# A change to a kernel

A Trainium2 kernel in raw Bass. Each change is traced through the code before it is run; then its result is given, and at the end why.

## The inputs

From the reference program:

~~~python
D_MODEL = 1024
BATCH = 1
SEQ = 128
DEPTH = 2
DEC_BATCH = 1
DEC_SEQ = 256
PAST_LEN = 128
GRID_W = 64
HEAD_DIM = 64
DIFF_HEADS = 4
GQA_HEADS = 8
GQA_KV_HEADS = 2
GQA_GROUP = GQA_HEADS // GQA_KV_HEADS
DIFF_WIDTH = DIFF_HEADS * 2 * HEAD_DIM
GQA_WIDTH = GQA_HEADS * HEAD_DIM
KV_WIDTH = GQA_KV_HEADS * HEAD_DIM
MIX_WIDTH = DIFF_WIDTH + GQA_WIDTH
IN_COLS = 3 * DIFF_WIDTH + GQA_WIDTH + 2 * KV_WIDTH
IN_SPLITS = (DIFF_WIDTH, 2 * DIFF_WIDTH, 3 * DIFF_WIDTH,
             3 * DIFF_WIDTH + GQA_WIDTH, 3 * DIFF_WIDTH + GQA_WIDTH + KV_WIDTH)
D_FF = 2816
N_EXPERTS = 8
TOP_K = 2
N_DENSE = (DEPTH + 1) // 2
N_MOE = DEPTH // 2
Q_BLOCK = 128
ROPE_THETA = 10000.0
EPS = 1e-6
DEEPNORM_ALPHA = (2 * DEPTH) ** 0.25
DEEPNORM_BETA = (8 * DEPTH) ** -0.25
kernel_name = "hybrid_diffusion_diffattn_gqa_moe_step"
~~~

The reference program's inputs, by name, type and shape:

~~~text
x_prompt: float32 [1, 128, 1024]
x_sample: float32 [1, 256, 1024]
cache_a_k: float32 [1, 2, 128, 4, 2, 64]
cache_a_v: float32 [1, 2, 128, 4, 128]
cache_b_k: float32 [1, 2, 128, 2, 64]
cache_b_v: float32 [1, 2, 128, 2, 64]
c: float32 [1, 1024]
c_ctx: float32 [1024]
w_ada: float32 [2, 1024, 6144]
b_ada: float32 [2, 6144]
w_in: float32 [2, 1024, 2304]
w_out: float32 [2, 1024, 1024]
diff_lambda: float32 [2, 4, 64]
diff_subln: float32 [2, 128]
qk_norm_gain: float32 [2, 2, 64]
ln_gain: float32 [2, 2, 1024]
ln_bias: float32 [2, 2, 1024]
w_ffn_gate: float32 [1, 1024, 2816]
w_ffn_up: float32 [1, 1024, 2816]
w_ffn_down: float32 [1, 2816, 1024]
w_router: float32 [1, 1024, 8]
w_moe_gate: float32 [1, 8, 1024, 2816]
w_moe_up: float32 [1, 8, 1024, 2816]
w_moe_down: float32 [1, 8, 2816, 1024]
~~~

## The kernel

This version passes the check below. Parts that the changes do not touch are left out, as marked.

~~~python
import math
from contextlib import ExitStack
import numpy as np
import concourse.bass as bass
from concourse import mybir
F32 = mybir.dt.float32
F32R = mybir.dt.float32r
I32 = mybir.dt.int32
ALU = mybir.AluOpType
ACT = mybir.ActivationFunctionType
AX = mybir.AxisListType.X
P = 128
D = 1024
KD = D // P
DEPTH = 2
NT = 3
HD = 64
DH, GH, GKV = 4, 8, 2
# ... lines 19 to 24 left out
FC = 256
NCH = F // FC
NE = 8
GRID_W = 64
EPS = 1e-6
ALPHA = (2 * DEPTH) ** 0.25
# ... lines 31 to 33 left out
GU_SLOTS = 3
D_SLOTS = 3
# ... lines 36 to 42 left out
C_ID, C_UP, C_ONES = 0, 128, 256
C_COS, C_SIN = 384, 512
C_SEL = 640
C_PIECE = 896
C_LOW = 920
# ... lines 48 to 53 left out
C_ORDER = C_LEVEL + 11
C_END = C_ORDER + 3 * 8
SLOTS_PADDED = 1152
FS = 512
NSUPER = 6
RING = 11
GRANULES = 33
# ... lines 61 to 65 left out
STEPS = 33
HELD = 4
TABLE = 10
T_KIND, T_BASE, T_REST, T_PART, T_ROW, T_EVEN, T_ODD = [TABLE * k for k in range(7)]
# ... lines 70 to 75 stand in the diff
    return [(GRANULES * turn + 6 * sc, sc, (turn + sc) % 2 if sc < NSUPER - 1 else turn)
            for turn in range(2) for sc in range(NSUPER)]
def blocks_of(groups, tail, partner):
    out = [(0, P * g, 2 * g, 0) for g in range(groups)]
    if tail:
        out.append((tail, P * groups, 2 * groups, 0))
    if partner:
        out.append((partner, WIDEST, 2 * groups + (tail > 0), 1))
    return out
def steps_of(blocks, paired):
    out = []
    for n, (at, sc, role) in enumerate(supers_of(paired)):
        mine = [b for b, block in enumerate(blocks) if block[3] == role]
        full = [b for b in mine if blocks[b][0] == 0]
# ... lines 90 to 97 stand in the diff
def gu_granule(at, sc, kc):
    return (at + kc // 2, kc % 2) if sc < NSUPER - 1 else (at + kc // 4, kc % 4)
def d_granule(at, sc, f):
    return at + (4 + f // 2 if sc < NSUPER - 1 else 2), f % 2
def granule_of(pos):
    sc, q = divmod(pos, 6)
    kind = "gu" if q < (4 if sc < NSUPER - 1 else 2) else "d"
# ... lines 105 to 110 left out
def step_shape(sc, kind):
    last = sc == NSUPER - 1
    if kind == 0:
        return P, FC
    if kind == 2:
        return P, P if last else FC
    return 64 if last else P, P
SINGLES = [(0, 1, 0), (0, 2, 0), (1, 0, 0), (1, 1, 0), (1, 2, 0), (2, 0, 0), (2, 1, 0), (2, 2, 0), (3, 0, 0)]
VARIANTS = SINGLES + [(groups, tail, partner) for groups in (1, 2) for tail in range(3) for partner in (1, 2)]
def shape_constants():
# ... lines 121 to 131 left out
    pos = np.arange(2 * P)
# ... lines 133 to 158 left out
def build(nc, x_prompt, x_sample, cache_a_k, cache_a_v, cache_b_k, cache_b_v, c, c_ctx, w_ada,
# ... lines 160 to 163 left out
    with ctx:
        def sb(name, shape, dt=F32):
            return ctx.enter_context(nc.sbuf_tensor(name, shape, dt))
        def sb_two(name, shape):
            with nc.sbuf_tensor(name, shape, F32) as values:
                pass
            return values, sb(name + "_parts", shape, F32R)
        def sem(name):
# ... lines 172 to 178 stand in the diff
        qkv = qkv_flat[:, 0:NT * COLS].rearrange("p (i d) -> p i d", i=NT)
        scratch, scratch_parts = sb_two("scratch", [P, KD * SLOTS_PADDED])
        cache_a = sb("cache_a", [P, 2, DW])
        small = sb("small", [P, 1152])
# ... lines 183 to 194 stand in the diff
        lam_exp = sb("lam_exp", [P, 2])
        neg_lam = sb("neg_lam", [P, 1])
        subln = small[:, 896:1024]
        qk_gain = small[:, 1024:1152].rearrange("p (a d) -> p a d", a=2)
# ... lines 199 to 207 left out
        mv = sb("mv", [P, 2])
        mv_end = sb("mv_end", [P, NT, 2])
        shift = sb("shift", [P, NT])
        w_rt = sb("w_rt", [P, KD, NE])
# ... lines 212 to 218 stand in the diff
        gates = sb("gates", [P, NT, NE])
        gsum = sb("gsum", [P, NT])
        slot_of = sb("slot_of", [P, NT, NE])
        where = sb("where", [P, NT, 2])
# ... lines 223 to 232 left out
        row_gate = sb("row_gate", [P, 2, NT])
        row_at = sb("row_at", [P, 2, NT], I32)
        wanted = sb("wanted", [P, 2, NE])
        ahead_of = sb("ahead_of", [P, 2, NE])
        counted = sb("counted", [P, 4])
        alone = sb("alone", [P, 2, NE])
# ... lines 239 to 245 stand in the diff
        proj_w_hi = d_ring_parts
        out_w_hi = scratch_parts[:, 0:2048]
        proj_in_hi = scratch_parts[:, 5632:8704].rearrange("p (k t) -> p k t", k=KD)
        pT = scratch[:, 7168:8704].rearrange("p (s c k) -> p s c k", s=2, c=2)
        hT_all = scratch[:, :].rearrange("p (k t) -> p k t", k=KD)
        hid_e = cst[:, C_IOTA:C_IOTA + 512].rearrange("p (s f) -> p s f", s=2)
        hidT_e = cst[:, C_COS:C_COS + 512].rearrange("p (s f) -> p s f", s=2)
# ... lines 253 to 256 left out
        hidT_lo = scratch_parts[:, 8064:8576].rearrange("p (s f t) -> p s f t", s=2, f=2)
        o_flat = o[:, :, :].rearrange("p i d -> p (i d)")
        ffn_in_hi = o_parts[:, :, :].rearrange("p i d -> p (i d)").rearrange("p (k t) -> p k t", k=KD)
# ... lines 260 to 266 stand in the diff
        pick_first = hT[:, :, :].rearrange("p k t -> p (k t)")[:, 0:NT * HALF_SLOTS].rearrange("p (i t) -> p i t", i=NT)
        mixed_end = hT[:, :, :].rearrange("p k t -> p (k t)")[:, 0:D]
        turned = small[:, 0:4 * NE * NE].rearrange("p (n a e) -> p n a e", n=4, a=NE)
        compared = small[:, 4 * NE * NE:6 * NE * NE].rearrange("p (n a e) -> p n a e", n=2, a=NE)
        in_turn = small[:, 6 * NE * NE:7 * NE * NE].rearrange("p (a e) -> p a e", a=NE)
        before = small[:, 7 * NE * NE:8 * NE * NE].rearrange("p (a e) -> p a e", a=NE)
        rope_a = o_flat[:, 0:512]
        rope_b = o_flat[:, 512:1024]
# ... lines 275 to 280 stand in the diff
        late_rows = y_sb
        y_rows = nc.dram_tensor("y_rows", (ROWS_MAX + 4 * P, D), F32, kind="Internal").ap()
        ps = ctx.enter_context(nc.psum_tensor("ps", [P, 8, 512], F32))
        ident = cst[:, C_ID:C_ID + P]
# ... lines 285 to 289 left out
        gu_landed = [sem(f"gu_landed{k}") for k in range(GU_SLOTS)]
        d_landed = [sem(f"d_landed{k}") for k in range(D_SLOTS)]
# ... lines 292 to 323 left out
        gu_mm = sem("gu_mm")
# ... lines 325 to 327 left out
        hidT_copied = sem("hidT_copied")
        hidT_rest = sem("hidT_rest")
# ... lines 330 to 350 left out
        gather_mm = sem("gather_mm")
        gather_act = sem("gather_act")
        gather_dve = sem("gather_dve")
        slots_cleared = sem("slots_cleared")
        ring_landed = [sem(f"ring_landed{k}") for k in range(RING)]
        gu_freed = sem("gu_freed")
        d_freed = sem("d_freed")
        hTg_act = sem("hTg_act")
        hTg_dve = sem("hTg_dve")
        hTg_rest_act = sem("hTg_rest_act")
        hTg_rest_dve = sem("hTg_rest_dve")
        y_mm = sem("y_mm")
# ... lines 363 to 368 stand in the diff
        early_landed = [sem(f"early_landed{i}") for i in range(NT)]
        late_landed = [sem(f"late_landed{i}") for i in range(NT)]
        shift_ready = sem("shift_ready")
# ... lines 372 to 379 left out
        DENSE = NT * NCH
# ... lines 381 to 396 left out
        gu_value, used = [], [0] * GU_SLOTS
# ... lines 398 to 433 left out
        def expert_loop(eng, at_top, run):
            on = [eng.engine]
            name = f"experts_{eng.engine.name}"
            count = nc.alloc_registers(f"{name}_t", engines=on)
            nc.regs_mov(count, 0)
            nc.br(f"{name}_top", engines=on)
            ahead = []
            last = len(VARIANTS) - 1
# ... lines 442 to 472 left out
        def _(sp):
# ... lines 474 to 509 left out
            def freed(t, pos):
                kind, _, _, k = granule_of(pos)
# ... lines 512 to 539 left out
            for i in range(NT):
                sp.wait_ge(out_ready[i], 1)
                dst = y_prompt[0] if i == 0 else y_sample[0][P * (i - 1):P * i, :]
# ... lines 543 to 545 left out
        def _(pool):
# ... lines 547 to 565 left out
            def load_ln(l, which):
                dst = ln_rows(2 * l + which)
                pool.dma_start(dst[0], ln_gain[l, which].partition_broadcast(P)).then_inc(ln_loaded, 16)
                pool.dma_start(dst[1], ln_bias[l, which].partition_broadcast(P)).then_inc(ln_loaded, 16)
            pool.memset(cond[:, :, :], 0.0).then_inc(pads_cleared, 1)
            pool.memset(bada[:, :], 0.0).then_inc(pads_cleared, 1)
# ... lines 572 to 574 left out
            pool.dma_start(bada[0:12, :], b_ada[0].rearrange("(j n) -> j n", n=512)).then_inc(bada_loaded, 16)
            pool.dma_start(cst[:, :], consts).then_inc(first_loaded, 16)
# ... lines 577 to 579 left out
            for l in range(DEPTH):
# ... lines 581 to 601 left out
                if l == 0:
                    pool.wait_ge(ada_mm, 12)
                    pool.dma_start(bada[0:12, :], b_ada[1].rearrange("(j n) -> j n", n=512)).then_inc(bada_loaded, 16)
# ... lines 605 to 607 left out
                else:
                    pool.wait_ge(gather_mm, 16)
                if l == 0:
                    rstds(3, 1)
# ... lines 612 to 623 stand in the diff
                pool.tensor_tensor(rstd[:, i:i + 1], var_in[:, i:i + 1], neg_half[:, i:i + 1],
                                   ALU.pow).then_inc(rstd_ready, 1)
                if i == 0:
                    pool.wait_ge(ln_loaded, 128)
# ... lines 628 to 633 left out
        def _(act):
            def copy_ada_row(l, j):
                a = 12 * l + j
                act.wait_ge(ada_mm, a + 1)
                if j >= 10:
                    dst = gate2_rows[:, j - 10, :]
                    if l:
                        act.wait_ge(ada_expanded, 16)
                else:
                    dst = ada_row[:, :]
                    if a:
                        act.wait_ge(ada_expanded, 16 * l + ada_expands_before(j))
                act.activation(dst, ps[:, piece_bank(l, j), :], ACT.Copy).then_inc(ada_row_copied, 1)
            def split_proj_weight(l, h):
                k, value, _, hi = proj_half(l, h)
# ... lines 649 to 658 left out
                act.activation(hi, value, ACT.Copy).then_inc(weight_hi, 1)
            def split_ffn_weight(q):
                ch, part = divmod(q, 3)
                value, _, hi = ffn_part(q)
                if part < 2:
                    k = dense_gu + ch
                    act.wait_ge(gu_landed[gu_slot[k]], gu_value[k])
                    if ch >= 2:
                        act.wait_ge(gu_mm, NT * (ch - 1))
# ... lines 668 to 709 left out
            def copy_qkv(l, place):
                n = ORDER[place]
                c0, w = PIECE_COLS[n]
                for i in range(NT):
                    q = 15 * l + 3 * place + i
                    act.wait_ge(qkv_mm, q + 1)
                    dst, src = qkv[:, i, c0:c0 + w], ps[:, (3 * place + i) % 4, 0:w]
                    if n == 3:
                        dst = dst.rearrange("p (h g d) -> p g h d", g=GKV, d=HD)
                        src = src.rearrange("p (g h d) -> p g h d", g=GKV, d=HD)
                    act.activation(dst, src, ACT.Copy).then_inc(qkv_copied, 1)
            def copy_qt(l, gs):
                for g in gs:
# ... lines 723 to 725 left out
                    dst = {0: qT[:, 0:4, t0:t0 + P], 1: kT[:, 0:4, t0:t0 + P], 3: qT[:, 4:8, t0:t0 + P],
# ... lines 727 to 838 left out
            for n, k in enumerate(HALF_ORDER):
                act.wait_ge(hTok_mm, n + 1)
                act.activation(h_hi[:, k // 2, 512 * (k % 2):512 * (k % 2) + 512], ps[:, 1 + k, :],
                               ACT.Copy).then_inc(hTok_hi, 1)
# ... lines 843 to 845 left out
            def columns(base, rest, part):
                act.activation(hT[:, 0:4, 0:P], hT_all[:, 0:4, bass.ds(base, P)], ACT.Copy).then_inc(hTg_act, 1)
                act.activation(hT[:, 0:4, P:WIDEST], hT_all[:, 0:4, bass.ds(rest, WIDEST - P)], ACT.Copy)
                act.activation(hT[:, 0:4, WIDEST:TOKENS], hT_all[:, 0:4, bass.ds(part, TOKENS - WIDEST)],
                               ACT.Copy).then_inc(hTg_rest_act, 1)
            for m in range(0, 16, 2):
                if m == 8:
                    act.wait_ge(pick_ready, 2)
                    act.wait_ge(gather_act, 4)
                    act.wait_ge(gather_dve, 4)
                    columns(0, P, WIDEST)
                act.wait_ge(gather_mm, m + 1)
                act.activation(hT_all[:, m % KD, HALF_SLOTS * (m // KD):HALF_SLOTS * (m // KD) + HALF_SLOTS], ps[:, GATHER_BANKS[m % 4], 0:HALF_SLOTS],
                               ACT.Copy).then_inc(gather_act, 1)
            act.wait_ge(gather_act, 8)
            act.wait_ge(gather_dve, 8)
            act.wait_ge(slots_cleared, 1)
            act.wait_ge(rows_cleared, 16 * -(-ROWS_MAX // P))
            act.wait_ge(sched_ready, 1).then_inc(rows_out, STORES)
            act.wait_ge(sched_ready, 1).then_inc(y_act, HELD)
            def expert(t, ng, tail, partner):
                turns = 2 if partner else 1
                s0 = t * STEPS + DENSE
                blocks = blocks_of(ng, tail, partner)
                steps = steps_of(blocks, partner > 0)
                _, ends = ends_of(steps, blocks)
                def counted_to(k):
                    return 1 if k < len(steps) - 1 else 1 + turns * STEPS - len(steps)
                def silu_step(k):
                    _, _, sc, b, _ = steps[k]
                    rows, f = step_shape(sc, blocks[b][0])
                    act.wait_ge(gu_mm, s0 + (k + 1))
                    act.activation(hid_e[0:rows, k % 2, 0:f], ps[0:rows, 6 + k % 2, 0:f], ACT.Silu).then_inc(
                        sil_ready, counted_to(k))
# ... lines 880 to 888 stand in the diff
                                  for at, w in ((T_BASE, P), (T_REST, WIDEST - P), (T_PART, TOKENS - WIDEST))]
                        if partner:
                            act.wait_ge(gu_mm, s0 + turns * STEPS).then_inc(hTg_act, 1)
                            act.wait_ge(gu_mm, s0 + turns * STEPS).then_inc(hTg_rest_act, 1)
# ... lines 893 to 899 stand in the diff
                y0 = t * HELD + HELD * (turns - 1)
                act.wait_ge(rows_out, t * STORES + STORES)
                for n, k in enumerate(sorted(ends)):
                    b = ends[k]
                    kind, _, bank, _ = blocks[b]
                    count = 1 if n < len(blocks) - 1 else turns * HELD - len(blocks) + 1
                    act.wait_ge(y_mm, y0 + (n + 1))
# ... lines 907 to 912 left out
                    ins.then_inc(y_act, count)
                act.wait_ge(y_act, t * HELD + HELD * (turns + 1))
                act.wait_ge(y_dve, t * HELD + HELD * (turns + 1))
                left = STORES * turns
                for b, (kind, _, _, role) in enumerate(blocks):
                    tall = {0: P, 1: 32, 2: 64}[kind]
                    row = rows[role] + (0 if role else P * b)
                    act.dma_start(y_rows[bass.ds(row, tall), :], y_sb[0:tall, b, :]).then_inc(rows_out, 16)
                    left -= 16
                if left:
# ... lines 923 to 928 stand in the diff
            for i in range(NT):
                act.wait_ge(shift_ready, i + 1)
                act.activation(x[:, i, :], x[:, i, :], ACT.Identity, bias=shift[:, i:i + 1],
                               scale=rstd[:, i:i + 1]).then_inc(normed, 1)
        @block.vector
        def _(dve):
# ... lines 935 to 945 left out
            def copy_expansion(l, k):
                dve.wait_ge(ada_expanded, 16 * l + k + 1)
                if k < 4 or 8 <= k < 12:
                    j = k if k < 4 else k - 2
                    s = j // 2 if j < 4 else j // 2 - 1
                    dst = mod[:, s, 4 * (j % 2):4 * (j % 2) + 4, :]
# ... lines 952 to 958 left out
            def weight_rest(value, lo, hi):
                n_weight[0] += 1
                dve.wait_ge(weight_hi, n_weight[0])
                dve.tensor_tensor(lo, value, hi.bitcast(F32), ALU.subtract).then_inc(weight_lo, 1)
            def input_rest(dst, value, hi):
                n_input[0] += 1
                dve.wait_ge(input_hi, n_input[0])
                dve.tensor_tensor(dst, value, hi.bitcast(F32), ALU.subtract).then_inc(input_lo, 1)
# ... lines 967 to 1402 left out
            dve.tensor_reduce(row_gate[:, 0, :], gates[:, :, :], AX, ALU.add)
            link(dve.tensor_scalar(row_f[:, :, :], row_f[:, :, :], -1.0, None, ALU.add))
            dve.tensor_copy(row_at[:, :, :], row_f[:, :, :]).then_inc(rows_placed, 1)
            dve.wait_ge(slots_cleared, 1)
            dve.wait_ge(gather_dve, 8)
            dve.wait_ge(gather_act, 8)
            dve.wait_ge(sched_ready, 1).then_inc(y_dve, HELD)
# ... lines 1410 to 1419 stand in the diff
                s0 = t * STEPS + DENSE
# ... lines 1421 to 1430 stand in the diff
                        if partner:
                            dve.wait_ge(gu_mm, s0 + k).then_inc(hTg_dve, 1)
                            dve.wait_ge(gu_mm, s0 + k).then_inc(hTg_rest_dve, 1)
                    dve.wait_ge(sil_ready, s0 + (k + 1))
# ... lines 1435 to 1444 stand in the diff
                for n, k in enumerate(sorted(ends)):
                    b = ends[k]
                    kind, _, bank, _ = blocks[b]
                    count = 1 if n < len(blocks) - 1 else turns * HELD - len(blocks) + 1
                    dve.wait_ge(y_mm, y0 + (n + 1))
                    if kind == 0:
                        ins = dve.tensor_copy(y_sb[:, b, 512:1024], ps[:, bank + 1, :])
# ... lines 1452 to 1457 left out
                    ins.then_inc(y_dve, count)
            def first_product(t, variant):
                with dve.If(variant > 1):
                    dve.wait_ge(sil_ready, t * STEPS + (DENSE + 1))
                    dve.tensor_tensor(hid_e[:, 0, 0:FC], hid_e[:, 0, 0:FC], ps[:, 6, FC:2 * FC], ALU.mult).then_inc(hid_ready, 1)
            expert_loop(dve, first_product, expert)
            def last_rows(i):
                dve.wait_ge(late_landed[i], 16)
# ... lines 1466 to 1485 left out
            dve.wait_ge(folded, 2 * NT)
# ... lines 1487 to 1498 left out
        def _(pe):
# ... lines 1500 to 1518 left out
            def ada_expand(l, k):
# ... lines 1520 to 1525 left out
                else:
                    half, cd = k % 4 // 2, k % 2
# ... lines 1528 to 1690 left out
            for l in range(DEPTH):
# ... lines 1692 to 1735 left out
                for i in range(NT):
                    t = slice(P * i, P * i + P)
                    for n in range(2):
                        for kc in range(KD):
                            _, _, lo, hi = proj_half(l, 10 + 2 * n + kc // 4)
# ... lines 1741 to 1817 left out
            for hf in range(2):
                pe.wait_ge(pick_ready, hf + 1)
                for kc in range(KD):
                    m = KD * hf + kc
                    if m >= 4:
                        pe.wait_ge(gather_dve if m % 2 else gather_act, (m - 4) // 2 + 1)
# ... lines 1824 to 1830 left out
                    ins.then_inc(gather_mm, 1)
            pe.wait_ge(sched_ready, 1)
            def expert(t, ng, tail, partner):
                turns = 2 if partner else 1
                s0 = t * STEPS + DENSE
                blocks = blocks_of(ng, tail, partner)
# ... lines 1837 to 1842 stand in the diff
                        pe.wait_ge(ring_landed[pos % RING], t * (32 * (GRANULES // RING)) + 32 * (pos // RING + 1))
                def ends_super(k):
                    return k + 1 == len(steps) or steps[k + 1][0] > steps[k][0]
                def ends_granule(k, q):
                    users = [m for m, (n, _, _, b, h) in enumerate(steps)
                             if n == steps[k][0] and (blocks[b][0] or h == q)]
                    return k == users[-1]
                def counted_to(k):
                    return 1 if k < len(steps) - 1 else 1 + turns * STEPS - len(steps)
                def gate_up_of(k, half):
                    _, at, sc, b, h = steps[k]
                    kind, col, _, _ = blocks[b]
                    w = FS if sc < NSUPER - 1 else FC
                    nk = 2 if sc < NSUPER - 1 else 4
                    last_user = ends_super(k)
                    frees_first = k == 1 and half == 0 and ends_super(0)
                    bank = 6 + k % 2
                    for kc in range(4 * half, 4 * half + 4):
                        pos, r = gu_granule(at, sc, kc)
                        landed(pos)
                        wt = ring[pos % RING].rearrange("p (k a f) -> p k a f", k=nk, a=2)[:, r, :, :]
                        st, sp_ = kc == 0, kc == KD - 1
                        first = None
# ... lines 1866 to 1868 left out
                        elif kind == 2:
                            f = w // 2
                            for j in range(2):
# ... lines 1872 to 1874 left out
                                first = first or ins
                        else:
                            for j in range(w // P):
# ... lines 1878 to 1880 left out
                                first = first or ins
                        if frees_first and kc == 0:
                            first.then_inc(gu_freed, 1)
                        if last_user and r == nk - 1 and not sp_:
                            ins.then_inc(gu_freed, 1)
                    if half:
                        ins.then_inc(gu_mm, counted_to(k))
                def turn_of(k):
                    _, _, sc, b, _ = steps[k]
                    _, f = step_shape(sc, blocks[b][0])
                    pe.wait_ge(hid_ready, s0 + (k + 1))
                    for q in range(f // P):
                        ins = pe.transpose(ps[:, 6 + k % 2, P * q:P * q + P], hid_e[:, k % 2, P * q:P * q + P], ident)
                    ins.then_inc(hidT_mm, counted_to(k))
                def down_of(k):
                    n_super, at, sc, b, h = steps[k]
                    kind, _, bank, _ = blocks[b]
                    w = FS if sc < NSUPER - 1 else FC
                    pe.wait_ge(hidT_copied, s0 + (k + 1))
                    frees = k + 1 < len(steps) and ends_super(k + 1)
                    fs = range(2 * h, 2 * h + 2) if kind == 0 else range(w // P)
                    for f in fs:
                        pos, r = d_granule(at, sc, f)
                        landed(pos)
                        wt = ring[pos % RING][:, D * r:D * r + D]
                        st, sp_ = k in starts and f == fs[0], k in ends and f == fs[-1]
                        if kind == 0:
                            for n in range(2):
                                ins = pe.matmul(ps[:, bank + n, :], hidT_e[:, k % 2, P * (f - fs[0]):P * (f - fs[0]) + P],
                                                wt[:, 512 * n:512 * n + 512], start=st, stop=sp_)
                                if frees and f == fs[0] and n == 0:
                                    ins.then_inc(gu_freed, 1)
                        elif kind == 2:
                            c = P * (f % 2) + 64 * (f // 2) if w == FS else 64 * f
                            for n in range(2):
                                ins = pe.matmul(ps[64 * n:64 * n + 64, bank, :], hidT_e[:, k % 2, c:c + 64],
                                                wt[:, 512 * n:512 * n + 512], start=st, stop=sp_)
                                if frees and f == fs[0] and n == 0:
                                    ins.then_inc(gu_freed, 1)
                        else:
                            for n in range(4):
                                ins = pe.matmul(ps[32 * n:32 * n + 32, bank, 0:256], hidT_e[:, k % 2, 32 * f:32 * f + 32],
                                                wt[:, 256 * n:256 * n + 256], start=st, stop=sp_)
                                if frees and f == fs[0] and n == 0:
                                    ins.then_inc(gu_freed, 1)
                        if r == 1 and sc < NSUPER - 1 and ends_granule(k, f // 2):
# ... lines 1927 to 1951 stand in the diff
                            pe.wait_ge(gather_act, 8)
# ... lines 1953 to 1959 stand in the diff
                    pe.wait_ge(hTg_dve, t + 1)
                    for kc in range(KD):
                        pos, r = gu_granule(0, 0, kc)
                        if r == 0:
                            pe.wait_ge(ring_landed[pos], t * (32 * (GRANULES // RING)) + 32)
                        wt = ring[pos].rearrange("p (k a f) -> p k a f", k=2, a=2)[:, r, :, :]
                        ins = pe.matmul(ps[:, 6, :].rearrange("p (a f) -> p a f", a=2), hT[:, kc, 0:P], wt[:, :, 0:FC],
                                        start=(kc == 0), stop=(kc == KD - 1))
                    ins.then_inc(gu_mm, 1)
# ... lines 1969 to 1976 left out
def kernel(**inputs):
# ... lines 1978 to 1984 left out
    for name, a in arrays.items():
        args.append(nc.dram_tensor(name, a.shape, mybir.dt.from_np(a.dtype), kind="ExternalInput").ap())
    for i, shape in enumerate(_OUTS):
        args.append(nc.dram_tensor(f"out_{i}", shape, F32, kind="ExternalOutput").ap())
# ... lines 1989 to 1991 left out
~~~

## The check

Each version is built for the chip and then run in the instruction-level simulator with its race detector on. The run must end, and the outputs must be finite and agree with the reference within bounds. A version can fail by a data race, a semaphore race, a deadlock, NaN or inf, wrong values, a read of memory that it has not written, or a refusal by the build. The simulator fills memory that was never written with NaN and refuses most reads of bytes that still belong to an earlier tile.

## Change 1, to the kernel above

~~~diff
--- before.py
+++ after.py
@@ -70,6 +70,10 @@
 ROWS_MAX = 1248
 STORES = 48
 WIDEST = 320
+HI_SLOTS = 7
+SUBS = 66
+RAWS = 7
+RESTS = 22
 def supers_of(paired):
     if not paired:
         return [(6 * sc, sc, 0) for sc in range(NSUPER)]
@@ -90,8 +94,41 @@
         small = [b for b in mine if blocks[b][0]]
         halves = [[(n, at, sc, b, h) for b in full] for h in range(2 if sc < NSUPER - 1 else 1)]
         small = [(n, at, sc, b, 0) for b in small]
-        out += halves[0][:1] + small + halves[0][1:] + [q for half in halves[1:] for q in half]
+        first = halves[0][:1] if n == 0 else []
+        out += first + small + halves[0][len(first):] + [q for half in halves[1:] for q in half]
     return out
+def is_split(ng):
+    return ng in (1, 2)
+def subs_of(steps, blocks):
+    out, place = [], {}
+    for k in range(1, len(steps) + 1):
+        for kind, m, count in (("gu", k, 4), ("d", k - 1, 2)):
+            if 0 < m < len(steps):
+                n, at, sc, b, h = steps[m]
+                if blocks[b][0] == 0 and (kind, n, h) not in place:
+                    place[kind, n, h] = len(out)
+                    out += [(kind, k, n, at, sc, h, j) for j in range(count)]
+    return out, place
+def raw_steps(steps, blocks):
+    gate_up, down, count = {0: 0}, {}, 0
+    for k, (n, _, _, b, _) in enumerate(steps):
+        if blocks[b][3] == 0 and (blocks[b][0] or (k == 0 and sum(1 for q in blocks if q[0] == 0) > 1)):
+            gate_up[n] = k
+            down[n] = count
+            count += 1
+    return gate_up, down, count
+def split_steps(steps, blocks):
+    return [k for k, step in enumerate(steps) if k and blocks[step[3]][0] == 0]
+def sub_view(buffers, sub):
+    kind, _, _, at, sc, h, j = sub
+    if kind == "d":
+        pos, r = d_granule(at, sc, 2 * h + j)
+        return pos, buffers[pos % RING][:, D * r:D * r + D].rearrange("p (q f) -> p q f", q=4)
+    if sc < NSUPER - 1:
+        pos = at + j
+        return pos, buffers[pos % RING].rearrange("p (q f) -> p q f", q=4)[:, :, FC * h:FC * h + FC]
+    pos = at + j // 2
+    return pos, buffers[pos % RING][:, D * (j % 2):D * (j % 2) + D].rearrange("p (q f) -> p q f", q=4)
 def ends_of(steps, blocks):
     users = [[k for k, step in enumerate(steps) if step[3] == b] for b in range(len(blocks))]
     return {u[0]: b for b, u in enumerate(users)}, {u[-1]: b for b, u in enumerate(users)}
@@ -172,7 +209,7 @@
             return ctx.enter_context(nc.semaphore(name))
         gu_ring, gu_ring_parts = sb_two("gu_ring", [P, GU_SLOTS, KD * 512])
         d_ring, d_ring_parts = sb_two("d_ring", [P, D_SLOTS, 2 * D])
-        cst = sb("cst", [P, C_END])
+        cst, cst_parts = sb_two("cst", [P, C_END])
         x = sb("x", [P, NT, D])
         hT, hT_parts = sb_two("hT", [P, KD, TOKENS])
         qkv_flat, qkv_flat_parts = sb_two("qkv", [P, 8192])
@@ -183,12 +220,12 @@
         cache_b = small[:, 0:2 * KVW].rearrange("p (a d) -> p a d", a=2)
         o, o_parts = sb_two("o", [P, NT, D])
         gate = sb("gate", [P, 2, D])
-        ada_row = sb("ada_row", [P, 512])
+        ada_rows_two, ada_rows_parts = sb_two("ada_rows_two", [P, 1024])
+        ada_row, bada = ada_rows_two[:, 0:512], ada_rows_two[:, 512:1024]
         gate2_rows = sb("gate2_rows", [P, 2, 512])
         mod = sb("mod", [P, 4, KD, 2])
         cond_raw = sb("cond_raw", [P, 2, KD])
         cond = small[:, 256:512].rearrange("p (k c) -> p k c", k=KD)
-        bada = sb("bada", [P, 512])
         lam_in = small[:, 512:768].rearrange("p (a d) -> p a d", a=4)
         lam_tmp = small[:, 768:896].rearrange("p (a d) -> p a d", a=2)
         lam_sum = sb("lam_sum", [P, 2])
@@ -212,7 +249,7 @@
         logit = sb("logit", [P, NT, NE])
         top = sb("top", [P, NT])
         expo = sb("expo", [P, NT, NE])
-        pairs = sb("pairs", [P, 2, NT * NE * NE])
+        pairs, pairs_parts = sb_two("pairs", [P, 2, NT * NE * NE])
         pair, pair2 = pairs[:, 0, :], pairs[:, 1, :]
         place = sb("place", [P, NT, NE])
         chosen = sb("chosen", [P, NT, NE])
@@ -239,7 +276,7 @@
         leads = sb("leads", [P, NE])
         table_f = sb("table_f", [P, 7, TABLE])
         sched = sb("sched", [P, 7 * TABLE], I32)
-        squares = sb("squares", [P, 768])
+        squares, squares_parts = sb_two("squares", [P, 1024])
         qT = scratch[:, 0:3072].rearrange("p (h t) -> p h t", h=8)
         kT = scratch[:, 3072:5632].rearrange("p (h t) -> p h t", h=5)
         prob = scratch[:, 5632:7168].rearrange("p (s c k) -> p s c k", s=2, c=2)
@@ -260,7 +297,10 @@
         ln_par = o_flat[:, 0:2 * D].rearrange("p (a d) -> p a d", a=2)
         mixed = o_flat[:, 2 * D:3 * D]
         pick = o_parts[:, :, :].rearrange("p i d -> p (i d)")[:, 0:NT * SLOTS].rearrange("p (i t) -> p i t", i=NT)
-        early_rows = o
+        early_rows = small[:, 0:D]
+        hT_hi = o_parts[:, :, :].rearrange("p i d -> p (i d)")[:, 0:2 * D].rearrange("p (k t) -> p k t", k=KD)
+        hidT_hi_e = cst_parts[:, C_COS:C_COS + 512].rearrange("p (s f) -> p s f", s=2)
+        hidT_lo_e = [cst_parts[:, C_UP:C_UP + 256], pairs_parts[:, :, :].rearrange("p a q -> p (a q)")[:, 0:256]]
         ln_par_first = [qkv_flat[:, 6144:7168], cache_a[:, :, :].rearrange("p a d -> p (a d)")]
         ln_par_dense = [qkv_flat[:, 6144:7168], gate2_rows[:, :, :].rearrange("p a d -> p (a d)")]
         ln_par_end = [cache_a[:, :, :].rearrange("p a d -> p (a d)"), gate2_rows[:, :, :].rearrange("p a d -> p (a d)")]
@@ -275,6 +315,11 @@
         ffn_w_hi = [qkv_flat_parts[:, 0:6144], scratch_parts[:, 0:6144]]
         ring = ([gu_ring[:, k // 2, 2048 * (k % 2):2048 * (k % 2) + 2048] for k in range(2 * GU_SLOTS)]
                 + [d_ring[:, k, :] for k in range(D_SLOTS)] + [qkv_flat[:, 0:2048], qkv_flat[:, 2048:4096]])
+        ring_parts = ([gu_ring_parts[:, k // 2, 2048 * (k % 2):2048 * (k % 2) + 2048] for k in range(2 * GU_SLOTS)]
+                      + [d_ring_parts[:, k, :] for k in range(D_SLOTS)]
+                      + [qkv_flat_parts[:, 0:2048], qkv_flat_parts[:, 2048:4096]])
+        hi_slots = ([o_parts[:, 2, :], ada_rows_parts[:, :], squares_parts[:, :]]
+                    + [qkv_flat_parts[:, 4096 + D * j:4096 + D * j + D] for j in range(4)])
         h_hi = qkv_flat_parts[:, 0:NT * D].rearrange("p (i d) -> p i d", i=NT)
         h_lo = qkv_flat_parts[:, 4096:4096 + NT * D].rearrange("p (i d) -> p i d", i=NT)
         y_sb = qkv_flat[:, 4096:4096 + HELD * D].rearrange("p (b d) -> p b d", b=HELD)
@@ -363,6 +408,12 @@
         y_act = sem("y_act")
         y_dve = sem("y_dve")
         folded = sem("folded")
+        hT_hi_ready = sem("hT_hi_ready")
+        hT_lo_ready = sem("hT_lo_ready")
+        sub_hi = sem("sub_hi")
+        sub_lo = sem("sub_lo")
+        sub_used = sem("sub_used")
+        raw_down = sem("raw_down")
         rows_out = sem("rows_out")
         rows_cleared = sem("rows_cleared")
         rows_placed = sem("rows_placed")
@@ -612,12 +663,18 @@
                 else:
                     load_ln(1, 1)
             pool.wait_ge(rows_placed, 1)
-            for when, dst, landed in ((0, early_rows, early_landed), (1, late_rows, late_landed)):
-                pool.wait_ge(rows_out, STORES * (NE + when))
-                for i in range(NT):
-                    pool.indirect_dma_start(dst[:, i, :], None, y_rows[0:ROWS_MAX, :],
-                                            bass.IndirectOffsetOnAxis(ap=row_at[:, when, i:i + 1], axis=0)
-                                            ).then_inc(landed[i], 16)
+            pool.wait_ge(rows_out, STORES * NE)
+            for i in range(NT):
+                if i:
+                    pool.wait_ge(folded, 2 * i)
+                pool.indirect_dma_start(early_rows, None, y_rows[0:ROWS_MAX, :],
+                                        bass.IndirectOffsetOnAxis(ap=row_at[:, 0, i:i + 1], axis=0)
+                                        ).then_inc(early_landed[i], 16)
+            pool.wait_ge(rows_out, STORES * (NE + 1))
+            for i in range(NT):
+                pool.indirect_dma_start(late_rows[:, i, :], None, y_rows[0:ROWS_MAX, :],
+                                        bass.IndirectOffsetOnAxis(ap=row_at[:, 1, i:i + 1], axis=0)
+                                        ).then_inc(late_landed[i], 16)
             for i in range(NT):
                 n_rstd[0] += 1
                 pool.wait_ge(var_ready, n_rstd[0])
@@ -880,9 +937,32 @@
                 def copy_turned(k):
                     _, _, sc, b, _ = steps[k]
                     _, n = step_shape(sc, blocks[b][0])
+                    dst = hidT_hi_e if k in in_parts else hidT_e
                     act.wait_ge(hidT_mm, s0 + (k + 1))
-                    act.activation(hidT_e[:, k % 2, 0:n], ps[:, 6 + k % 2, 0:n], ACT.Copy).then_inc(
+                    act.activation(dst[:, k % 2, 0:n], ps[:, 6 + k % 2, 0:n], ACT.Copy).then_inc(
                         hidT_copied, counted_to(k))
+                in_parts = split_steps(steps, blocks) if is_split(ng) else []
+                subs = subs_of(steps, blocks)[0] if is_split(ng) else []
+                seen = set()
+                def split_high(i):
+                    pos, raw = sub_view(ring, subs[i])
+                    if pos not in seen:
+                        seen.add(pos)
+                        act.wait_ge(ring_landed[pos % RING], t * (32 * (GRANULES // RING)) + 32 * (pos // RING + 1))
+                    if i == 0:
+                        act.wait_ge(rows_out, t * STORES + STORES)
+                    if i >= HI_SLOTS:
+                        act.wait_ge(sub_used, t * SUBS + (i - HI_SLOTS + 1))
+                    act.activation(hi_slots[i % HI_SLOTS].rearrange("p (q f) -> p q f", q=4), raw, ACT.Copy).then_inc(
+                        sub_hi, 1 if i < len(subs) - 1 else 1 + turns * SUBS - len(subs))
+                def subs_before(k):
+                    return [i for i, sub in enumerate(subs) if sub[1] == k]
+                if not subs:
+                    act.wait_ge(gather_mm, 16).then_inc(sub_hi, turns * SUBS)
+                if turns > (ng > 0):
+                    act.wait_ge(gather_mm, 16).then_inc(hT_hi_ready, turns - (ng > 0))
+                for i in subs_before(1):
+                    split_high(i)
                 for k in range(1 if ng else 0, len(steps) + 1):
                     if k == len(steps):
                         places = [act.value_load(sched[0:1, bass.ds(t + (at + turns), 1)], min_val=0, max_val=SLOTS_PADDED - w)
@@ -893,7 +973,13 @@
                     if k:
                         copy_turned(k - 1)
                     if k < len(steps):
+                        ahead = subs_before(k + 1)
+                        early = ahead[:2] if len(ahead) > 2 else []
+                        for i in early:
+                            split_high(i)
                         silu_step(k)
+                        for i in ahead[len(early):]:
+                            split_high(i)
                 columns(*places)
                 rows = [act.value_load(sched[0:1, bass.ds(t + (T_ROW + role), 1)], min_val=0, max_val=ROWS_MAX)
                         for role in range(turns)]
@@ -923,6 +1009,10 @@
                     act.wait_ge(y_act, t * HELD + HELD * (turns + 1)).then_inc(rows_out, left)
             def first_silu(t, variant):
                 with act.If(variant > 1):
+                    act.wait_ge(hTg_rest_act, t + 1)
+                    act.wait_ge(hTg_dve, t + 1)
+                    act.wait_ge(hTg_rest_dve, t + 1)
+                    act.activation(hT_hi, hT[:, :, 0:2 * P], ACT.Copy).then_inc(hT_hi_ready, 1)
                     act.wait_ge(gu_mm, t * STEPS + (DENSE + 1))
                     act.activation(hid_e[:, 0, 0:FC], ps[:, 6, 0:FC], ACT.Silu).then_inc(sil_ready, 1)
             expert_loop(act, first_silu, expert)
@@ -1410,10 +1500,10 @@
             dve.wait_ge(rows_placed, 1)
             def fold(i):
                 dve.wait_ge(early_landed[i], 16)
-                dve.scalar_tensor_tensor(out=early_rows[:, i, :], in0=early_rows[:, i, :], scalar=row_gate[:, 0, i:i + 1],
+                dve.scalar_tensor_tensor(out=early_rows, in0=early_rows, scalar=row_gate[:, 0, i:i + 1],
                                          in1=gate[:, min(i, 1), :], op0=ALU.mult, op1=ALU.mult).then_inc(folded, 1)
                 dve.wait_ge(folded, 2 * i + 1)
-                dve.scalar_tensor_tensor(out=x[:, i, :], in0=x[:, i, :], scalar=ALPHA, in1=early_rows[:, i, :],
+                dve.scalar_tensor_tensor(out=x[:, i, :], in0=x[:, i, :], scalar=ALPHA, in1=early_rows,
                                          op0=ALU.mult, op1=ALU.add).then_inc(folded, 1)
             def expert(t, ng, tail, partner):
                 turns = 2 if partner else 1
@@ -1421,10 +1511,53 @@
                 blocks = blocks_of(ng, tail, partner)
                 steps = steps_of(blocks, partner > 0)
                 _, ends = ends_of(steps, blocks)
+                in_parts = split_steps(steps, blocks) if is_split(ng) else []
+                subs = subs_of(steps, blocks)[0] if is_split(ng) else []
+                raw_gate_up, raw_downs, _ = raw_steps(steps, blocks)
+                waited = set()
+                def split_low(i):
+                    _, raw = sub_view(ring, subs[i])
+                    _, low = sub_view(ring_parts, subs[i])
+                    kind, _, n, _, _, _, _ = subs[i]
+                    if (kind, n) not in waited:
+                        waited.add((kind, n))
+                        if kind == "gu" and n in raw_gate_up:
+                            dve.wait_ge(gu_mm, s0 + (raw_gate_up[n] + 1))
+                        if kind == "d" and n in raw_downs:
+                            dve.wait_ge(raw_down, t * RAWS + (raw_downs[n] + 1))
+                    dve.wait_ge(sub_hi, t * SUBS + (i + 1))
+                    dve.tensor_tensor(low, raw, hi_slots[i % HI_SLOTS].rearrange("p (q f) -> p q f", q=4).bitcast(F32),
+                                      ALU.subtract).then_inc(
+                                          sub_lo, 1 if i < len(subs) - 1 else 1 + turns * SUBS - len(subs))
+                def subs_before(k):
+                    return [i for i, sub in enumerate(subs) if sub[1] == k]
+                def turned_rest(k):
+                    n = step_shape(steps[k][2], 0)[1]
+                    dve.wait_ge(hidT_copied, s0 + (k + 1))
+                    dve.tensor_tensor(hidT_lo_e[k % 2][:, 0:n], ps[:, 6 + k % 2, 0:n],
+                                      hidT_hi_e[:, k % 2, 0:n].bitcast(F32), ALU.subtract).then_inc(
+                                          hidT_rest, 1 if k != in_parts[-1] else 1 + turns * RESTS - len(in_parts))
+                if subs:
+                    dve.wait_ge(hT_hi_ready, t + 1)
+                    dve.wait_ge(gu_mm, s0 + 1)
+                    dve.tensor_tensor(hT_parts[:, :, 0:P * ng], hT[:, :, 0:P * ng], hT_hi[:, :, 0:P * ng].bitcast(F32),
+                                      ALU.subtract).then_inc(hT_lo_ready, turns)
+                    for i in subs_before(1):
+                        split_low(i)
+                else:
+                    dve.wait_ge(gather_mm, 16).then_inc(sub_lo, turns * SUBS)
+                    dve.wait_ge(gather_mm, 16).then_inc(hidT_rest, turns * RESTS)
+                    dve.wait_ge(gather_mm, 16).then_inc(hT_lo_ready, turns)
                 for k, (_, _, sc, b, _) in enumerate(steps):
                     rows, f = step_shape(sc, blocks[b][0])
                     if k == 0 and ng:
                         continue
+                    if k - 1 in in_parts:
+                        turned_rest(k - 1)
+                    ahead = subs_before(k + 1)
+                    early = ahead[:2] if len(ahead) > 2 else []
+                    for i in early:
+                        split_low(i)
                     if k == len(steps) - 1:
                         places = [dve.value_load(sched[0:1, bass.ds(t + (at + turns), 1)], min_val=0, max_val=SLOTS_PADDED - w)
                                   for at, w in ((T_BASE, P), (T_REST, WIDEST - P), (T_PART, TOKENS - WIDEST))]
@@ -1435,10 +1568,14 @@
                     dve.tensor_tensor(hid_e[0:rows, k % 2, 0:f], hid_e[0:rows, k % 2, 0:f],
                                       ps[0:rows, 6 + k % 2, f:2 * f], ALU.mult).then_inc(
                                           hid_ready, 1 if k < len(steps) - 1 else 1 + turns * STEPS - len(steps))
+                    for i in ahead[len(early):]:
+                        split_low(i)
                     if 3 <= k <= 5 and not partner:
                         with dve.If(t == NE - 1):
                             fold(k - 3)
                 first_columns(places[0])
+                if len(steps) - 1 in in_parts:
+                    turned_rest(len(steps) - 1)
                 other_columns(*places[1:])
                 y0 = t * HELD + HELD * (turns - 1)
                 dve.wait_ge(rows_out, t * STORES + STORES)
@@ -1837,6 +1974,66 @@
                 steps = steps_of(blocks, partner > 0)
                 starts, ends = ends_of(steps, blocks)
                 seen = set()
+                in_parts = split_steps(steps, blocks) if is_split(ng) else []
+                subs, sub_at = subs_of(steps, blocks) if is_split(ng) else ([], {})
+                _, raw_downs, n_raw = raw_steps(steps, blocks)
+                def ready(i):
+                    pe.wait_ge(sub_lo, t * SUBS + (i + 1))
+                def used(ins, i):
+                    ins.then_inc(sub_used, 1 if i < len(subs) - 1 else 1 + turns * SUBS - len(subs))
+                def high_and_low(i, r):
+                    c = slice(512 * r, 512 * r + 512)
+                    low = sub_view(ring_parts, subs[i])[1][:, 2 * r:2 * r + 2, :]
+                    return hi_slots[i % HI_SLOTS][:, c].rearrange("p (a f) -> p a f", a=2), low
+                def last_in_parts(k):
+                    return blocks[steps[k][3]][1] == P * (ng - 1)
+                def gate_up_in_parts(k, half):
+                    n, _, sc, b, h = steps[k]
+                    col = blocks[b][1]
+                    nk = 2 if sc < NSUPER - 1 else 4
+                    bank = ps[:, 6 + k % 2, :].rearrange("p (a f) -> p a f", a=2)
+                    for kc in range(4 * half, 4 * half + 4):
+                        i = sub_at["gu", n, h] + kc // 2
+                        if kc % 2 == 0:
+                            ready(i)
+                        w_hi, w_lo = high_and_low(i, kc % 2)
+                        t_hi, t_lo = hT_hi[:, kc, col:col + P], hT_parts[:, kc, col:col + P]
+                        pe.matmul(bank, t_hi, w_hi, start=(kc == 0), stop=False)
+                        ins = pe.matmul(bank, t_lo, w_hi, start=False, stop=False)
+                        if kc % 2 and last_in_parts(k):
+                            used(ins, i)
+                        ins = pe.matmul(bank, t_hi, w_lo, start=False, stop=(kc == KD - 1))
+                        if ends_super(k) and kc % nk == nk - 1 and kc < KD - 1:
+                            ins.then_inc(gu_freed, 1)
+                    if half:
+                        ins.then_inc(gu_mm, counted_to(k))
+                def down_in_parts(k):
+                    n_super, _, sc, b, h = steps[k]
+                    bank = blocks[b][2]
+                    pe.wait_ge(hidT_rest, DENSE + t * RESTS + (in_parts.index(k) + 1))
+                    frees = k + 1 < len(steps) and ends_super(k + 1)
+                    for j in range(2):
+                        i = sub_at["d", n_super, h] + j
+                        ready(i)
+                        t_hi = hidT_hi_e[:, k % 2, P * j:P * j + P]
+                        t_lo = hidT_lo_e[k % 2][:, P * j:P * j + P]
+                        for c in range(2):
+                            w_hi, w_lo = high_and_low(i, c)
+                            out = ps[:, bank + c, :].rearrange("p (a f) -> p a f", a=2)
+                            st, sp_ = k in starts and j == 0, k in ends and j == 1
+                            ins = pe.matmul(out, t_hi, w_hi, start=st, stop=False)
+                            if frees and j == 0 and c == 0:
+                                ins.then_inc(gu_freed, 1)
+                            ins = pe.matmul(out, t_lo, w_hi, start=False, stop=False)
+                            if c and last_in_parts(k):
+                                used(ins, i)
+                            ins = pe.matmul(out, t_hi, w_lo, start=False, stop=sp_)
+                    if sc < NSUPER - 1 and last_in_parts(k):
+                        ins.then_inc(d_freed, 1)
+                    if sc == NSUPER - 1 and partner and last_in_parts(k):
+                        ins.then_inc(y_mm, HELD)
+                    elif k == max(ends):
+                        ins.then_inc(y_mm, HELD)
                 def landed(pos):
                     if pos not in seen:
                         seen.add(pos)
@@ -1927,25 +2124,38 @@
                             ins.then_inc(d_freed, 1)
                     if sc == NSUPER - 1 and n_super < len(supers_of(partner > 0)) - 1 and ends_granule(k, 0):
                         ins.then_inc(y_mm, HELD)
+                    if in_parts and n_super in raw_downs and blocks[b][3] == 0 and (k or ng > 1):
+                        done = raw_downs[n_super] if k else 0
+                        ins.then_inc(raw_down, 1 if done < n_raw - 1 else 1 + turns * RAWS - n_raw)
                     if partner and k == max(ends):
                         ins.then_inc(y_mm, HELD)
-                    elif k in ends and not partner:
+                    elif k in ends and not partner and not in_parts:
                         ins.then_inc(y_mm, 1 if k < max(ends) else HELD - len(blocks) + 1)
                 if ng == 0:
                     pe.wait_ge(hTg_act, t + 1)
                     pe.wait_ge(hTg_dve, t + 1)
+                if not in_parts:
+                    pe.wait_ge(gather_act, 8).then_inc(sub_used, turns * SUBS)
+                if not in_parts or n_raw == 0:
+                    pe.wait_ge(gather_act, 8).then_inc(raw_down, turns * RAWS)
                 for k in range(len(steps) + 1):
                     if k == 1:
                         pe.wait_ge(hTg_rest_act, t + 1)
                         pe.wait_ge(hTg_rest_dve, t + 1)
+                    if in_parts and k == in_parts[0]:
+                        pe.wait_ge(hT_lo_ready, t + 1)
                     if k == 0 and ng:
                         seen.update(gu_granule(0, 0, kc)[0] for kc in range(KD))
                         continue
-                    if k < len(steps):
+                    if k in in_parts:
+                        gate_up_in_parts(k, 0)
+                    elif k < len(steps):
                         gate_up_of(k, 0)
                     if k:
                         turn_of(k - 1)
-                    if k < len(steps):
+                    if k in in_parts:
+                        gate_up_in_parts(k, 1)
+                    elif k < len(steps):
                         gate_up_of(k, 1)
                     if k:
                         if k == 1:
@@ -1953,7 +2163,10 @@
                             pe.wait_ge(gather_dve, 8)
                             pe.wait_ge(y_act, t * HELD + HELD)
                             pe.wait_ge(y_dve, t * HELD + HELD)
-                        down_of(k - 1)
+                        if k - 1 in in_parts:
+                            down_in_parts(k - 1)
+                        else:
+                            down_of(k - 1)
             def first_step(t, variant):
                 with pe.If(variant > 1):
                     pe.wait_ge(hTg_act, t + 1)
~~~

### Trace

1. The hunks, in the diff's order.
 - Constants `HI_SLOTS = 7`, `SUBS = 66`, `RAWS = 7`, `RESTS = 22`.
 - `steps_of`: the full block comes before the small one only when `n == 0`. New helpers `subs_of`, `raw_steps`, `sub_view` and others.
 - `cst`, `pairs`, `squares` and ada row/bada become `sb_two`; `squares` grows by 256 columns.
 - `early_rows` moves from `o` to `small[:, 0:D]`. `hT_hi` takes o columns 0:2D. The `hi_slots` are o[2], the ada rows, `squares` and qkv 4096:8192.
 - Six new semaphores.
 - Pool: early gathers go one at a time, behind `folded`.
 - ACT: `split_high`, `hT_hi`, high copies of turned rows.
 - DVE: `fold` on a single row, `split_low`, `turned_rest`, low part of hT.
 - PE: `gate_up_in_parts`, `down_in_parts`, `raw_down`, `sub_used`, and the final `y_mm`.

2. Shapes. In an ordinary super `sub_view` gives [P, 4, 256], where q is (k, a). `high_and_low(i, kc % 2)` takes 512 columns of the slot and `2 * r:2 * r + 2` of the low view. Both are [P, 2, 256], matching the bank view. In the last super, sub j holds kc 2j and 2j+1 at `at + j // 2`, which agrees with `at + kc // 4`. Down sub j is f = 2h + j, 1024 columns. Each output is 512 fp32 columns, one bank. The Trainium skill's PSUM page allows exactly that.

3. Counts. For ng = 2, eleven (n, h) pairs give 11*4 + 11*2 = 66 subs, equal to `SUBS`. For ng = 1, (0, 0) is never split, leaving 60, and the last increment makes up the rest. `in_parts` has at most 5*4 + 2 - 1 = 21, below 22. Raw downs are one tail per super plus step 0, at most 7.

4. Does the in-place low write destroy weights that a raw step still needs? `split_low` waits for `gu_mm` at `raw_gate_up[n] + 1` and `raw_down` at `raw_downs[n] + 1`. In super 0 with ng = 2 and a tail, `raw_down` has step 0 as count 0 and the tail as count 1, so the wait is for 2. The new order of `steps_of` puts later tails before the full blocks. For ng = 1, step 0's down granule is never split. This closes.

5. Ring release. `d_freed` rises once per h through `last_in_parts(k)`, twice per ordinary super. Super 0 with ng = 1 gets its q = 0 release from `ends_granule` in the raw step. The last gate/up granule is released in the following down, after the PE's matmuls on it, and those in `gate_up_in_parts` waited for `sub_lo`. This agrees with the old totals.

6. Aliases. Is `o` still read by the gather when `hT_hi` is written? ACT has waited `gather_dve` at 8, which follows the sixteenth gather matmul. Slots 3 to 6 lie over `y_sb`; `split_high(0)` waits `rows_out` at `t * STORES + STORES`, so the previous stores have read it. `early_rows` is reloaded after `folded` reaches 2*i, which is the second fold operation. The last uses of `squares` and `C_UP` are on left-out lines.

7. hT. DVE overwrites `hT[:, :, 0:P * ng]` after `hT_hi_ready` and after `gu_mm` reaches s0 + 1, so ACT's copy and PE's raw step 0 are done. Tail columns begin at `P * ng` and partner columns at 320. PE waits `hT_lo_ready`. In a paired expert ACT also adds to `hT_hi_ready` with `act.wait_ge(gather_mm, 16).then_inc(...)`, following the activation. Could that trailing increment meet DVE's wait early? The PSUM page of the Trainium skill warns that a sequencer-only increment can precede completion of earlier engine work. Whether the builder makes it sequencer-only is not printed, so this remains a possible concern only.

8. Turned rows. `turned_rest(k)` reads bank 6 + k%2 after `hidT_copied`, so ACT and DVE do not read it together. PE's `down_in_parts(k)` waits `hidT_rest` before `gate_up(k + 2)` reuses the bank. `hidT_lo_e[k % 2]` is rewritten only after the turn of k + 2, which follows the down of k on PE. No overlap here.

9. Slot reuse. ACT writes slot i % 7 after `act.wait_ge(sub_used, t * SUBS + (i - HI_SLOTS + 1))`. The count protects a slot only if PE finishes subs in list order. For ng = 1, a middle super lists gu(n,1) and then d(n,0) at one k. PE runs `gate_up` of that k and then the down of k - 1, each with a `used`. The orders agree.

10. ng = 2, middle super, from step k. The list is gu(n,0) at k, d(n,0) at k+1, gu(n,1) at k+2, d(n,1) at k+3. The last block b1 marks use in gate_up(k+1), down(k+1), gate_up(k+3), down(k+3), the same order. The last super has just one h and agrees too.

11. ng = 2, super 0, no tail. The steps are 0: b0 h0 (raw), 1: b1 h0, 2: b0 h1, 3: b1 h1. `subs_of` skips m = 0. At k = 1 it lists gu(0,0) as subs 0–3. At k = 2 it takes `("gu", k, 4)` first, so gu(0,1) is subs 4–7, and then d(0,0) is subs 8–9. At k = 3, d(0,1) is subs 10–11. A tail shifts every k by one and keeps the order.

12. PE's uses in that super. gate_up(1) marks four: `sub_used` = 4. gate_up(2) is b0, whose column 0 is not P*(ng-1), so it marks none. down(1) is b1 and marks d(0,0): `sub_used` = 6. Only gate_up(3) marks gu(0,1), in the next iteration. So counts 5 and 6 come from subs 8 and 9, while subs 4 and 5 are still needed.

13. Does another wait protect slot 4? ACT splits sub 11 in iteration 2, after `silu_step(2)`. It needs `sub_used` >= 5, and 11 % 7 = 4 is sub 4's slot. PE reads slot 4 again in gate_up(3) for kc 0 and 1. `silu_step(2)` proves only gate_up(2). `sub_hi` and `sub_lo` follow the write and restrain nothing before it. PE's `ready(4)` was met long ago. ACT's write of `qkv_flat_parts[:, 5120:6144]` and PE's read are unordered. After the write the slot holds down weights, so values would also be wrong.

14. Forecast. Slot reuse in super 0 of any ng = 2 expert is the leading fault, found by the race detector before values are compared. It needs an expert with two full blocks, and the routing counts are not printed. The increment in step 7 ranks second. Without a two-block expert, the riskiest access would be the in-place low write, which the raw waits close. A data race is the forecast.

Verdict before the run: it fails with a data race (chance of passing: 42 in 100).

### Result

The version failed with a data race.

~~~text
RaceCondition: Single-core race (core 0)
WRITE(qkv_parts) without proper synchronization with prior op READ(qkv_parts) which is PE instruction #5402, but this WRITE is only synchronized with PE instructions through #5393.
Prior Instruction I-46699 :  PE Matmult out=[dt.float32@ps_set+3072:[[4096, 128], [1, 512]]] in=[dt.float32r@qkv_parts_set+5120:[[8192, 128], [1, 512]], dt.float32r@hT_parts_set+128:[[3072, 128], [1, 128]]] start_tensor_calc=False stop_tensor_calc=False tile_size=(128, 128) tile_position=(0, 0) 
Current Instruction I-10453 : ACT Activation wait:S[sub_used]>=R[Activation_tmp_10450] out=[dt.float32r@qkv_parts_set+5120:[[8192, 128], [1, 1024]]] in=[dt.float32@gu_ring_set+11264:[[12288, 128], [1, 1024]], 0, 1, 0] func=ActivationFunctionType.Copy  update:S[sub_hi]++1
~~~

## Trying a fix

Steps 11 to 13 found it: `qkv_parts_set+5120` is `hi_slots[4]`, read at PE #5402 with `hT_parts_set+128`, the second block, while ACT's write is ordered only through #5393. `sub_used` is a bare count, so `subs_of` has to list each step's new parts by last use: d(0,0) before gu(0,1) here, but gate/up first where `ng` is 1. The increment of step 7 is mended too: its wait on `gather_mm` does not wait for the copy into `hT_hi`.

~~~diff
--- before.py
+++ after.py
@@ -103,10 +103,16 @@
     out, place = [], {}
     for k in range(1, len(steps) + 1):
+        fresh = []
         for kind, m, count in (("gu", k, 4), ("d", k - 1, 2)):
             if 0 < m < len(steps):
                 n, at, sc, b, h = steps[m]
                 if blocks[b][0] == 0 and (kind, n, h) not in place:
-                    place[kind, n, h] = len(out)
-                    out += [(kind, k, n, at, sc, h, j) for j in range(count)]
+                    last = max(q for q, step in enumerate(steps)
+                               if (step[0], step[4]) == (n, h) and blocks[step[3]][0] == 0)
+                    late = int(kind == "d")
+                    fresh.append((last + late, late, [(kind, k, n, at, sc, h, j) for j in range(count)]))
+        for _, _, group in sorted(fresh):
+            place[group[0][0], group[0][2], group[0][5]] = len(out)
+            out += group
     return out, place
 def raw_steps(steps, blocks):
@@ -961,5 +967,6 @@
                     act.wait_ge(gather_mm, 16).then_inc(sub_hi, turns * SUBS)
                 if turns > (ng > 0):
-                    act.wait_ge(gather_mm, 16).then_inc(hT_hi_ready, turns - (ng > 0))
+                    copied = act.wait_ge(hT_hi_ready, t + 1) if ng else act.wait_ge(gather_mm, 16)
+                    copied.then_inc(hT_hi_ready, turns - (ng > 0))
                 for i in subs_before(1):
                     split_high(i)
~~~

In super 0 with two full blocks the list becomes gu(0,0), d(0,0), gu(0,1), d(0,1), the order of PE's increments. Sub 11 then reuses d(0,0)'s slot. DVE now waits for `raw_down` before its product, but that down needs only earlier products, so no cycle appears. Totals stay at 66. `hT_hi_ready` stands at t + 1 after the copy, so the added wait ends. Left-out aliases of `squares` and `C_UP`, and unreached numerical checks, remain the main risk. Chance of passing: 73 in 100.

The patched version passed the check.

The run confirms the reordered list: the race is gone, and no deadlock or wrong value showed. It was not run on a chip. The patch cures the fault. It gives up an overlap: in super 0 with two full blocks, DVE now waits for `raw_down` before the product of b1 h0, and all four parts of gu(0,1) are split after it, where two came before it. No run tested the `hT_hi_ready` hunk alone, so no run shows the need for it. No printed line orders the old increment after the copy or after DVE's wait.

## Why change 1 failed

ACT reuses slot i % 7 once `sub_used` reaches `t * SUBS + (i - HI_SLOTS + 1)`, so the count protects a slot only if PE finishes the subs in list order. The fault comes from `(("gu", k, 4), ("d", k - 1, 2))` in `subs_of`. Before the change these matmuls read the ring's weights directly, with no `hi_slots` to reuse. A chip could be harmed too: the Trainium skill's overview page calls unsynchronised access by independent engines a real hazard.

The trace in hindsight. The forecast was right. Steps 11 to 13 decided it, and they hold. Step 13 worked the case without a tail, where the read falls in gate_up(3), bank 7; the message shows bank 6, so it is the tailed case of step 11's last sentence, gate_up(4). The routing doubt in step 14 is settled: a two-block expert did run. Step 6 left the last uses of `squares` and `C_UP` to left-out lines, and the pass raised nothing there. On step 7's doubt about the trailing increment, the failing run reported another race, and the patched version makes that increment wait for the copy.

To carry over. When a ring of slots is released by one running count, write the producer's list order beside the consumer's release order for every block count, above all in the first round where a special first step shifts the pairing.
